# A change to a kernel

A Trainium2 kernel in raw Bass. Each change is traced through the code before it is run; then its result is given, and at the end why.

## The inputs

From the reference program:

~~~python
D_MODEL = 1024
BATCH = 1
SEQ = 256
DEPTH = 1
HEAD_DIM = 64
N_HEADS_DIL = 8
N_HEADS_MOBA = 8
N_HEADS_SELF = N_HEADS_DIL + N_HEADS_MOBA
DIL_WIDTH = N_HEADS_DIL * HEAD_DIM
MOBA_WIDTH = N_HEADS_MOBA * HEAD_DIM
MIX_WIDTH = DIL_WIDTH + MOBA_WIDTH
DILATION_PAIRS = ((128, 1), (512, 4), (2048, 16))
MOBA_BLOCK = 256
MOBA_TOPK = 3
MOBA_QCHUNK = 16
N_BUCKETS = 32
MAX_DISTANCE = 2048
N_MEM = 256
N_HEADS_MEM = 4
HEAD_DIM_MEM = D_MODEL // N_HEADS_MEM
D_FF = 2816
CONV_WIDTH = 3
EPS = 1e-6
NEG_INF = -1e30
DEPTH_2 = 2
GRID_W = 64
CTX_LEN = 256
N_Q_HEADS = 8
N_KV_HEADS = 2
GQA_GROUP = N_Q_HEADS // N_KV_HEADS
HEAD_DIM_2 = 128
ATTN_WIDTH = N_Q_HEADS * HEAD_DIM_2
KV_WIDTH = N_KV_HEADS * HEAD_DIM_2
ROPE_THETA = 10000.0
ROPE_FREQS = HEAD_DIM_2 // 4
Q_BLOCK = 128
ATTN_SCALE = 1.0 / math.sqrt(HEAD_DIM_2)
GMLP_WIDTH = D_MODEL
GMLP_GROUPS = 4
GMLP_GROUP_DIM = GMLP_WIDTH // GMLP_GROUPS
CHUNK = 128
CONV_WIDTH_2 = D_MODEL
CONV_KERNEL = 31
N_BRANCHES = 3
def setup_inputs(seed=0):
    out = dict(first_inputs(seed))
    for name, value in second_inputs(seed + 1).items():
        if name != "x":
            out[name + "_2"] = value
    return out
def setup_inputs(seed=0):
    import zlib
    import numpy as np
    out = dict(_drawn_inputs(seed))
    spreads = {}
    factors = {'g_out_dil': 4.975,
     'g_out_moba': 4.935,
     'g_cross': 8.0,
     'g_mem': 8.0,
     'g_ffn': 4.575,
     'conv_b': 6.783,
     'ctx_2': 2.95,
     'q_norm_g_2': 8.0,
     'k_norm_g_2': 8.0,
     'conv_b_2': 7.782,
     'conv_norm_b_2': 8.0}
    for name, (base, spread) in spreads.items():
        noise = np.random.default_rng([zlib.crc32(name.encode()), seed]).standard_normal(out[name].shape)
        drawn = base * np.exp(spread * noise) if base else spread * noise
        out[name] = __import__('jax').numpy.asarray(drawn.astype(out[name].dtype))
    for name, factor in factors.items():
        out[name] = (out[name] * factor).astype(out[name].dtype)
    return out
~~~

## The kernel

This version passes the check below. Parts that the changes do not touch are left out, as marked.

~~~python
import math
from contextlib import ExitStack
import numpy as np
import concourse.bass as bass
from concourse import mybir
F32 = mybir.dt.float32
F32R = mybir.dt.float32r
I32 = mybir.dt.int32
ALU = mybir.AluOpType
ACT = mybir.ActivationFunctionType
AX = mybir.AxisListType
P = 128
S = 256
D = 1024
KT = D // P
NQ = 4
NW = 512
RING, LEAD = 5, 2
# ... lines 19 to 29 left out
Q_OFF, K_OFF = 0, 1024
# ... lines 31 to 34 left out
class Step:
    def __init__(self, kind, after=None, **args):
        self.kind, self.after = kind, after or {}
        self.of = args.get("of")
        self.l, self.s, self.h, self.g = args.get("l"), args.get("s"), args.get("h"), args.get("g")
        self.c, self.j, self.half = args.get("c"), args.get("j"), args.get("half")
        self.res, self.xn, self.src, self.dst = args.get("res"), args.get("xn"), args.get("src"), args.get("dst")
        self.slot, self.own, self.out = args.get("slot"), args.get("own"), args.get("out")
        self.scale, self.shift, self.imm, self.banks = (args.get(k) for k in ("scale", "shift", "imm", "banks"))
        self.ready, self.wait, self.tab, self.tk = (args.get(k) for k in ("ready", "wait", "tab", "tk"))
        self.rq, self.rk, self.gv, self.gu = (args.get(k) for k in ("rq", "rk", "gv", "gu"))
# ... lines 46 to 51 stand in the diff
        self.evac, self.w, self.n0, self.typ = (args.get(k) for k in ("evac", "w", "n0", "typ"))
        self.k0, self.nk, self.cols, self.units, self.aux = (args.get(k) for k in ("k0", "nk", "cols", "units", "aux"))
def toeplitz_constants():
    d = np.arange(384) - (P - 1)
# ... lines 56 to 75 left out
def make_plan():
    jobs = []
    def job(evac, w, n0, typ, slot, k0=0, nk=KT, n=NW, ready=None, **args):
        units = {8: [[0, 1], [2, 3], [4, 5], [6, 7]], 6: [[0, 1], [2, 3], [4], [5]],
                 "low": [[0], [1], [2], [3]], "high": [[4], [5], [6], [7]]}[nk]
        jb = Step("job", evac=evac, w=w, n0=n0, typ=typ, slot=slot, k0=k0, nk=nk, cols=n, units=units,
                             ready=ready or {}, aux=[[], [], [], []], **args)
        jobs.append(jb)
        return jb
    def put(jb, q, kind, **args):
        p = Step(kind, **args)
        jb.aux[q].append(p)
        return p
# ... lines 89 to 92 left out
    def transposed(jb, q, src, slot, ready, scale=None, shift=None, imm=1.0, banks=(0, 1, 2, 3)):
        return put(jb, q, "T", src=src, slot=slot, scale=scale, shift=shift, imm=imm, banks=banks,
                   after={"pe": ready})
    def ada_group(*places, solo=False, early=False):
        for jb, q in places:
            jb.aux[q].insert(len(jb.aux[q]) if early else 0, Step("ada", solo=solo, early=early or solo))
# ... lines 99 to 105 stand in the diff
    j_qa.ready = u
    j_qa.first, j_qa.aux[0] = [j_qa.aux[0][:1], [], j_qa.aux[0][1:], []], []
    put(j_qa, 1, "pp_c")
    j_ka = job("cp", "w_in", 512, "W", 0, ready=u, dst=("qT", 1))
# ... lines 110 to 114 left out
    j_va.after = {"act": [("pp_cols2", None, 0, 1)]}
    j_qb = job("cp", "w_in", 1536, "W", 0, ready=u, dst=("RA", 0))
    j_qb.after = {"act": [("t_pe", t_m, 4, 4)]}
# ... lines 118 to 123 left out
    j_vm0.after = {"act": [("pn_xn", st_m, 2, 2)]}
# ... lines 125 to 128 left out
        for i, (jb, q) in enumerate(slots):
# ... lines 130 to 143 left out
        ada_group(*odd[4 * i:4 * i + 4], solo=True)
    y_ready = {0: [("yn_lo", None, 0, 1)], 2: [("yn_lo", None, 0, 2)]}
    j_oa = [job("res", "w_out", n * NW, "A", 2, nk="low", ready={0: y_ready[0]}, res="x") for n in range(2)]
# ... lines 147 to 154 stand in the diff
    j_q0 = job("cp", "w_q", 0, "W", 0, ready=quarters(t_c), dst=("qT", 0))
    j_q1 = job("cp", "w_q", 512, "W", 0, dst=("qT", 1))
    j_ma = [job("res", "w_o", n * NW, "A", 1, nk="low", res="x") for n in range(2)]
    j_mb = [job("res", "w_o", n * NW, "A", 1, nk="high", res="x") for n in range(2)]
# ... lines 159 to 171 left out
    for half, jbs in enumerate((j_ma, j_mb)):
        for jb in jbs:
            jb.ready = {2 * i: [("ma_lo", mas[2 * half + i], 1, 1)] for i in range(2)}
# ... lines 175 to 181 stand in the diff
        slot = 1 + (c // 2) % 2
        gj = job("cgate", "w_gate", c * NW, "W", 0, n=n, ready=quarters(t_f), c=c)
        uj = job("up", "w_up", c * NW, "W", 0, n=n, c=c, out=slot)
        uj.gate = gj
        return uj
    def down(k, ups, nk):
        r = {0: [("up_lo", ups[0], 1, 1)], 2: [("up_lo", ups[1], 1, 1)]}
        jbs = []
        for n in range(2):
            jbs.append(job("res", "w_down", n * NW, "A", 1 + k % 2, k0=k * KT, nk=nk, ready=r, res="x"))
        return jbs
    def mods(jb, jt, l, s):
# ... lines 194 to 200 stand in the diff
    d0 = down(0, ups[0:2], 8)
    ups += [gate_up(c) for c in range(4, 6)]
    ada_group(*[(jb, q) for jb in d0 for q in (1, 3)])
    mods(ups[4], ups[5].gate, 0, "c")
# ... lines 205 to 212 stand in the diff
    CONV_AT = {"x": [0, 0, 1, 2, 1, 3, 3, 0, 3, 4, 5, 5, 6, 6, 6, 6], "c": [2, 2, 0, 2, 1, 3, 3, 0, 2, 4, 4, 6, 6, 5, 6, 5]}
    CONV_PE_AT = [(name, q) for name in ("gate2", "gate3", "branch2") for q in range(3)]
    def glu_jobs(l, t_h, slot, half):
        a = job("glu_a", f"win{l}", CG_OFF + half * NW, "W", slot, half=half, ready=quarters(t_h))
        return a, job("glu_g", f"win{l}", CG_OFF + D + half * NW, "W", slot, half=half, of=a)
    def mixer(l, s, t_h, slots, tab=None, kvc=None, first=None):
# ... lines 219 to 241 left out
        ba, bg, co = pair(0, "attn", a_), pair(1, "gmlp", b_), pair(2, "conv", b_)
# ... lines 243 to 254 left out
        kv.after = {"act": [("gl_o", gg0, 1, 1)]}
        rk = put(q0, 0, "rk", of=kv, s=s, tab=tab)
        q0.after = {"act": [("rk_done", rk, 1, 1)]}
        tk = put(q1, 2, "tk", of=rk, own=own)
        rq0 = put(q1, 0, "rq", of=q0, s=s, tab=tab)
        q1.after = {"act": [("rq_done", rq0, 1, 1)]}
        tq0 = put(ga1, 1, "tq", of=rq0, banks=(0, 1))
        rq1 = put(gg1, 0, "rq", of=q1, s=s, tab=tab)
        ga1.after = {"act": [("tk_pe", tk, 1, 1)]}
        gg1.after = {"act": [("rq_done", rq1, 1, 1)]}
# ... lines 265 to 286 left out
        ba[0].ready = ba[1].ready = {q: [("at_lo", at[2 * q + 1], 1, 1)] for q in range(NQ)}
# ... lines 288 to 295 left out
        ba[0].after = {"dve": [("sp_done", sp, 1, 1)]}
# ... lines 297 to 319 left out
        wo[0].ready = {q: [lo_of(t1 if q < 2 else t2, q + 1)] for q in range(NQ)}
        wo[0].after = {"dve": [("ln_lo", lo[1], 1, 1)]}
        return J, co, wo
    def ffn(l, s, host, wait, slot, qs=(0, 1, 2), jt=None):
# ... lines 324 to 330 stand in the diff
        def up2(c):
            f1.append(f10 if f10 and c == 0 else job("relu2", f"ff1{l}", c * NW, "W", i_, c=c, out=(o1, o2)[(c // 2) % 2], ready=quarters(t)))
        def dn(k):
            rr = {0: [("r2_lo", f1[2 * k], 1, 1)], 2: [("r2_lo", f1[2 * k + 1], 1, 1)]}
# ... lines 335 to 349 left out
    t_next = prenorm(d1[1], 2, d2[0], 2, 0, "c", 0, "RA", 0, [("ctx_in", None, 0, 16), ("cp_done", j_q0, 1, 1)])
# ... lines 351 to 358 left out
    t_next = prenorm(co[0], 0, wo[0], 3, 0, "x", 0, "qT", 2, [("fin_x", None, 0, 1)])
# ... lines 360 to 368 left out
    po_x = put(f10, 0, "po", res="x", wait=wo[1])
# ... lines 370 to 376 left out
    po_c = Step("po", res="c", wait=last_f2)
# ... lines 378 to 381 left out
    mods(f2[2], f2[3], 1, "x")
    t_c1 = prenorm(f2[4], 0, f2[5], 0, 1, "c", 0, "RA", 2, po=po_c)
    kvc = job("kv", "win1", K_OFF, "A", 2, ready=quarters(t_c1), own=0)
# ... lines 385 to 391 stand in the diff
    t = ffn(1, "x", f10, wo[1], 1, (0, 0, 0))
    f1, f2 = mlp_jobs(1, "x", t, (1, 0, 2), f10)
    tail = [Step("po", res="x", wait=f2[-1])]
    assert sum(p.kind == "ada" for jb in jobs for q in jb.aux for p in q) == LAYERS * 12 * NQ
    count = {}
    frees = dict(cp="cp_done", q="q_cp", kv="kv_cp", res="res_done", gelu="ge_out", glu_a="gl_a", glu_g="gl_th",
                 gate="ga_th", branch="br_out", relu2="r2_relu", acc0="ac_cp", acc="ac_add", accy="y_cp", ycp="y_cp",
                 cgate="cg_cp", up="up_mul")
    bank = {}
    def number(x, kind):
        x.n = count.get(kind, 0)
        count[kind] = x.n + 1
# ... lines 404 to 409 left out
    for jb in jobs + [None]:
        for p in ([x for q in (jb.first if jb is jobs[0] else []) + jb.aux for x in q] if jb else tail):
# ... lines 412 to 417 left out
            elif k in ("final", "gv_norm"):
                p.gb = gb_count
                gb_reader = {"final": ("fin_x", None, 0, 1), "gv_norm": ("gn_done", p, 1, 1)}[k]
            elif k == "T":
                assert 3 not in p.banks or not ad_open
# ... lines 423 to 428 stand in the diff
                    use(p, (3,), ("ad_cp", None, 0, p.n // NQ + 1))
                elif p.solo:
                    ad_adds += 1
# ... lines 432 to 501 left out
    for i, jb in enumerate(jobs):
        jb.i = i
        jb.two_back = jobs[i - 2] if i >= 2 else None
    units = [(jb, q) for jb in jobs for q in range(NQ)]
    stream = []
    for i, (jb, q) in enumerate(units):
        stream.append((jb, q))
        if i >= LEAD:
            host, host_q = units[i - LEAD]
            stream += [(p, None) for p in host.aux[host_q] if p.kind == "ada"]
    for at, (x, q) in enumerate(stream):
        if q is None:
            x.at = at
        else:
            x.at = [*x.at, at] if q else [at]
# ... lines 517 to 531 stand in the diff
    return i if x is None else x.n * per + i
def build(nc, A, out):
    jobs, tail, stream = make_plan()
    with ExitStack() as ctx:
        def sb(name, shape, dt=F32):
            return ctx.enter_context(nc.sbuf_tensor(name, shape, dt))
        sem = {n: ctx.enter_context(nc.semaphore(n)) for n in SEMS}
# ... lines 539 to 541 left out
        used = [ctx.enter_context(nc.semaphore(f"unit_used{q}")) for q in range(NQ)]
# ... lines 543 to 548 left out
        res = {"x": sb("xres", [P, 2 * D]), "c": sb("cres", [P, 2 * D])}
        RA, RB = sb("RA", [P, 2 * D]), sb("RB", [P, 2 * D])
        qT = sb("qT", [P, 8 * S])
# ... lines 552 to 557 left out
        GB = sb("GB", [P, D])
# ... lines 559 to 568 left out
        st = sb("st", [P, 16, 16])
        den = sb("den", [P, 64])
        tabT = sb("tabT", [N_BUCKETS, HEADS1])
        gps = ctx.enter_context(nc.psum_tensor("gps", [P, 2, 2 * NW], F32))
        aps = ctx.enter_context(nc.psum_tensor("aps", [P, 4, NW], F32))
        mod_dram = nc.dram_tensor("mod_dram", [LAYERS, 4, 6 * D], F32)
        grow_dram = nc.dram_tensor("grow_dram", [LAYERS, 2, 2, D], F32)
        toep_dram = nc.dram_tensor("toep_dram", [HEADS1, 384], F32)
        flat = {"RA": RA, "RB": RB, "qT": qT, "Yc": Yc, "xres": res["x"], "cres": res["c"]}
        def rows(t):
            return t[:, :].rearrange("p (m d) -> p m d", m=2)
# ... lines 580 to 582 left out
        bias = kvb[:, :, :].rearrange("p a b -> p (a b)")[:, 0:2 * 4 * S].rearrange("p (g h j) -> p g h j", g=2, h=4)
# ... lines 584 to 598 left out
        def wait(eng, *events):
            for e in events:
                eng.wait_ge(sem[e[0]], value(e))
        def ev(name, x, per=1, i=1):
            return (name, x, per, i)
# ... lines 604 to 615 left out
        def tiles(ap, a):
            return ap.rearrange("p (a b) -> p a b", a=a)
# ... lines 618 to 635 left out
                        sp.wait_ge(sem["ad_used"], prev.n + 1)
# ... lines 637 to 645 left out
            sp.wait_ge(sem["out_st"], 32)
        @block.gpsimd
        def _(pool):
# ... lines 649 to 694 left out
                pool.wait_ge(sem["ad_st"], 64 * 12 * (p.l + 1))
# ... lines 696 to 731 left out
                    pool.wait_ge(sem["po_x"], 2 * p.po_before)
# ... lines 733 to 735 left out
            def ada(p):
                if p.j == NQ - 1:
                    pool.wait_ge(sem["ad_add"], p.adds) if p.solo else pool.wait_ge(sem["ad_cp"], p.n // NQ + 1)
# ... lines 739 to 741 left out
                                           stage[32 * h + v:32 * h + v + 65:64, :]).then_inc(sem["ad_st"], 16)
            stages = dict(wsT=ws_load, ada=ada, toep=toep, ba=ba, ctx_load=ctx_load, modfin=modfin, modT=mod_t, gb=gb, tab=tab)
# ... lines 744 to 749 left out
        def _(pe):
# ... lines 751 to 754 left out
            def pp_c(p):
# ... lines 756 to 773 left out
                pe.wait_ge(sem["rb_in"], 48)
                mm(aps[0:HEADS1, 3, 0:384], tabT[:], OH, start=True, stop=True).then_inc(sem["tp_pe"], 1)
            def T(p):
# ... lines 777 to 783 stand in the diff
                        t = nc.tensor.transpose(aps[:, b, i * S + m * P:i * S + m * P + P],
                                                src[:, m, (2 * b + i) * P:(2 * b + i + 1) * P], ident[:])
                    if m:
                        t.then_inc(sem["t_pe"], t_step(p, b))
            def ba(p):
                free(p)
                wait(pe, *p.ready)
# ... lines 791 to 797 left out
            def baT(p):
# ... lines 799 to 804 left out
            def baV(p):
# ... lines 806 to 815 left out
            def ada(p):
# ... lines 817 to 825 left out
                t.then_inc(sem["ad_used"], 1)
# ... lines 827 to 833 left out
            def ma(p):
# ... lines 835 to 948 left out
            stages = dict(pp_c=pp_c, pp=pp, pp2=pp2, ada=ada, toep=toep, T=T, ba=ba, baT=baT, baV=baV, ynM=yn_sum, ma=ma, maT=maT, maV=maV,
                          modT=mod_t, tq=tq, tk=tk, at=at, atT=atT, atV=atV, spatial=spatial, wsT=ws_t,
                          diag_mm=diag_mm, ln_mu=ln_mu, ln_var=ln_var)
            def unit(jb, q):
# ... lines 953 to 958 left out
                for i, k in enumerate(ks):
                    first, last = q == 0 and i == 0, q == NQ - 1 and i == len(ks) - 1
# ... lines 961 to 974 left out
                t.then_inc(used[q], 1)
# ... lines 976 to 984 left out
        def _(act):
            A_ = nc.scalar.activation
            steps = [0]
            def link(ins):
                steps[0] += 1
                ins.then_inc(sem["act_step"], 1)
                act.wait_ge(sem["act_step"], steps[0])
            def squares(src, junk, line, name):
# ... lines 993 to 1004 stand in the diff
            def T(p):
                if p.scale:
                    wait(act, ("pp_cols", None, 0, 1) if p.scale[0] == "C1" else ("mf_c", None, 0, MODS[p.scale[1:3]] + 1))
                for b in p.banks:
                    wait(act, ev("t_pe", p, 4, b + 1))
                    if p.scale:
                        for i in range(2):
                            k = 2 * b + i
                            t = A_(ohi[:, p.slot, k, :], aps[:, b, i * S:(i + 1) * S], ACT.Identity,
                                   scale=column(p.scale, k), bias=column(p.shift, k) if p.shift else 0.0)
                    else:
                        t = A_(ohi[:, p.slot, 2 * b:2 * b + 2, :], tiles(bank(b), 2), ACT.Copy, scale=p.imm)
                    t.then_inc(sem["t_hi"], t_step(p, b))
            def pp_c(p):
                act.wait_ge(sem["pp_pc"], 1)
                A_(csb[:, 0, :], aps[:, 3, 0:16], ACT.Tanh, scale=0.5).then_inc(sem["pp_th"], 1)
            def ba(p):
                d0 = 16 + (p.n % 2) * 16
                for hh in range(2):
                    wait(act, ev("ba_nm", p, 2, hh + 1))
                    for m in range(2):
                        x = Pb[:, hh, 0:P] if m == 0 else Pb[:, hh, P:3 * P]
                        t = A_(x, x, ACT.Exp, bias=den[:, d0 + 2 * hh + m:d0 + 2 * hh + m + 1],
                               accum_out=den[:, d0 + 4 + 2 * hh + m:d0 + 5 + 2 * hh + m])
                    t.then_inc(sem["ba_p"], 1)
            def baT(p):
# ... lines 1031 to 1035 left out
            def baV(p):
                wait(act, ev("ba_pv", p.of))
                A_(RB[:, p.of.g * S:(p.of.g + 1) * S], aps[:, 0, 0:S], ACT.Copy).then_inc(sem["ba_y"], 1)
            def yn_squares(p):
# ... lines 1040 to 1046 left out
            def yn_hi(p):
                y = RB[:, p.half * 4 * S:(p.half + 1) * 4 * S]
                act.wait_ge(sem["yn_y"], p.half + 1)
                A_(ohi[:, p.slot, 4 * p.half:4 * p.half + 4, :], tiles(y, 4), ACT.Copy).then_inc(sem["yn_hi"], 1)
            def ma(p):
# ... lines 1052 to 1055 left out
                for m in range(2):
                    t = A_(Pb[:, m, 0:S], aps[:, 0, m * S:(m + 1) * S], ACT.Exp, scale=HD_MEM ** -0.5,
                           bias=den[:, d0 + 2 + m:d0 + 3 + m], accum_out=den[:, d0 + 4 + m:d0 + 5 + m])
# ... lines 1059 to 1106 left out
            def gv_sq(p):
                wait(act, ev("ge_out", p.gv[p.half]))
                j = slice(p.half * NW, (p.half + 1) * NW)
                for m in range(2):
                    A_(rows(RB)[:, m, j], rows(RA)[:, m, j], ACT.Square,
                       accum_out=st[:, 6, 2 * p.half + m:2 * p.half + m + 1]).then_inc(sem["gn_ss"], 1)
            def conv0(p):
                wait(act, ev("gl_o", p.job))
                for k in range(4 * p.half, 4 * p.half + 4):
                    t = A_(Yc[:, k * S:(k + 1) * S], GLP[:, k, 0:S], ACT.Identity, scale=CW[:, p.l, k:k + 1],
                           bias=C2[:, 44 * p.l + 32 + k:44 * p.l + 33 + k])
                t.then_inc(sem["cv_first"], 1)
            def diag(p):
# ... lines 1120 to 1122 left out
                for i in range(4):
                    t = A_(Pb[:, p.n % 2, i * P:(i + 1) * P], ident[:], ACT.Copy,
                           scale=CW[:, p.l, p.tap * KT + 4 + i:p.tap * KT + 5 + i])
                t.then_inc(sem["dg_ready"], 1)
            def ln_mu(p):
                wait(act, ev("ln_d", p), p.rb_free)
                A_(RB[:], Yc[:], ACT.Square).then_inc(sem["ln_sq"], 1)
            def ln_out(p):
                wait(act, ev("ln_n", p.of, 2, p.half + 1))
                half = slice(p.half * 4 * S, (p.half + 1) * 4 * S)
                for k in range(4 * p.half, 4 * p.half + 4):
                    y = Yc[:, k * S:(k + 1) * S]
                    t = A_(y, y, ACT.Identity, scale=C2[:, 44 * p.l + 16 + k:44 * p.l + 17 + k],
                           bias=C2[:, 44 * p.l + 24 + k:44 * p.l + 25 + k])
                link(t)
                A_(RB[:, half], Yc[:, half], ACT.Tanh, scale=0.5).then_inc(sem["ln_th"], 1)
                wait(act, ev("ln_r", p))
                A_(ohi[:, p.slot, 4 * p.half:4 * p.half + 4, :], tiles(RB[:, half], 4), ACT.Copy,
                   scale=0.5).then_inc(sem["ln_hi"], 1)
            def ada(p):
                if p.j == (0 if p.solo else NQ - 1):
                    act.wait_ge(sem["ad_used"], p.n + 1)
# ... lines 1145 to 1151 stand in the diff
                return p.kind in ("conv0", "diag") or p.kind == "ada" and not p.early
            def cp(jb, g):
                name, c = jb.dst
                if name == "cres":
# ... lines 1156 to 1160 left out
                t.then_inc(sem["cp_done"], 1)
            def q_rows(jb, g):
                A_(rows(RA)[:, :, jb.c * NW:(jb.c + 1) * NW], tiles(g, 2), ACT.Copy)
                A_(TT[:, 0, :], g, ACT.Square).then_inc(sem["q_cp"], 1)
            def kv_rows(jb, g):
# ... lines 1166 to 1168 left out
                A_(tiles(AB[:, 2 * S:4 * S], 2), gt[:, :, 0:S], ACT.Square).then_inc(sem["kv_cp"], 1)
            def gelu(jb, g):
                link(A_(TT[:, 0, :], g, ACT.Square))
                A_(TT[:, 0, :], TT[:, 0, :], ACT.Copy, scale=GELU_A * GELU_B, bias=GELU_A).then_inc(sem["ge_sq"], 1)
# ... lines 1173 to 1177 left out
            def glu_g(jb, g):
                A_(TT[:, 1, :], g, ACT.Tanh, scale=0.5).then_inc(sem["gl_th"], 1)
            def gate(jb, g):
                A_(AB[:] if jb.n % 2 == 0 else TT[:, 1, :], g, ACT.Tanh, scale=0.5).then_inc(sem["ga_th"], 1)
            def relu2(jb, g):
                t_ = TT[:, jb.n % 2, :]
                if jb.n:
                    act.wait_ge(sem["r2_lo"], jb.n - 1) if jb.n > 1 else None
                A_(t_, g, ACT.Relu).then_inc(sem["r2_relu"], 1)
            def relu2_hi(jb, g):
                t_ = TT[:, jb.n % 2, :]
                wait(act, ev("r2_sq", jb))
                k = (jb.c % 2) * 4
                A_(ohi[:, jb.out, k:k + 4, :], tiles(t_, 4), ACT.Copy).then_inc(sem["r2_hi"], 1)
            def acc0(jb, g):
# ... lines 1193 to 1198 stand in the diff
                if jb.po_before:
# ... lines 1200 to 1206 stand in the diff
                n = jb.cols // P
                if jb.n:
                    act.wait_ge(sem["cg_s"], jb.n)
                A_(GLP[:, 0:n, PAD2:PAD2 + S], tiles(g[:, 0:n * S], n), ACT.Copy).then_inc(sem["cg_cp"], 1)
            def cgate_tanh(jb, g):
                n = jb.cols // P
                wait(act, ev("cg_v", jb))
                A_(TT[:, 1, 0:n * S], Yc[:, 0:n * S], ACT.Tanh, scale=0.5).then_inc(sem["cg_t"], 1)
            def up(jb, g):
                n = jb.cols // P
                wait(act, ev("up_mul", jb))
                k = (jb.c % 2) * 4
                A_(ohi[:, jb.out, k:k + n, :], tiles(TT[:, 0, 0:n * S], n), ACT.Copy, scale=0.5).then_inc(sem["up_hi"], 1)
            evacs = dict(cp=cp, q=q_rows, kv=kv_rows, gelu=gelu, glu_a=glu_a, glu_g=glu_g, gate=gate, relu2=relu2, acc0=acc0,
                         ycp=ycp, accy=accy, cgate=cgate)
            second = dict(gelu=gelu_tanh, relu2=relu2_hi, cgate=cgate_tanh, up=up)
            def split(jb, q):
                at = jb.at[q]
                act.wait_ge(loaded[at % RING], 16 * (at // RING + 1))
                if jb.i:
                    act.wait_ge(used[q], jb.i)
# ... lines 1228 to 1233 left out
            for jb in jobs + [None]:
# ... lines 1235 to 1237 left out
                for q in range(NQ):
# ... lines 1239 to 1241 left out
                    if q == NQ - 1 and jb.evac in evacs:
                        act.wait_ge(used[NQ - 1], jb.i + 1)
                        wait(act, *jb.after.get("act", []))
# ... lines 1245 to 1247 left out
                    if q == NQ - 1 and jb.evac in second:
                        act.wait_ge(used[NQ - 1], jb.i + 1)
# ... lines 1250 to 1254 left out
        def _(dve):
            tt, ts, stt = nc.vector.tensor_tensor, nc.vector.tensor_scalar, nc.vector.scalar_tensor_tensor
            steps = [0]
            conv_ops = [0]
            def link(ins):
                steps[0] += 1
                ins.then_inc(sem["dve_step"], 1)
# ... lines 1262 to 1268 stand in the diff
                link(stt(y, t, 1.5, y, ALU.add, ALU.mult))
# ... lines 1270 to 1290 stand in the diff
                wait(dve, *p.after["dve"])
                dve.wait_ge(sem["fin_ss"], 2)
                w = rms(4, 2, 1.0 / D)
                dve.wait_ge(sem["gb_in"], 16 * p.gb)
# ... lines 1295 to 1297 left out
                t.then_inc(sem["fin_x"], 1)
            def po(p):
                wait(dve, p.wait.free)
# ... lines 1301 to 1307 stand in the diff
                    stt(x[:, m, :], y[:, m, :], w[:, m:m + 1], x[:, m, :], ALU.mult, ALU.add).then_inc(sem["po_x"], 1)
            def T(p):
                if p.scale:
                    wait(dve, ("pp_cols", None, 0, 1) if p.scale[0] == "C1" else ("mf_c", None, 0, MODS[p.scale[1:3]] + 1))
                for b in p.banks:
                    wait(dve, ev("t_hi", p, 4, b + 1))
# ... lines 1314 to 1328 left out
                    t.then_inc(sem["t_lo"], t_step(p, b))
            def pp_c(p):
# ... lines 1331 to 1335 left out
            def ada(p):
                if p.solo and p.j:
                    dve.wait_ge(sem["ad_used"], p.n + 1)
                    dve.wait_ge(sem["ad_cp"], p.n // NQ + 1)
                    if p.j > 1:
                        dve.wait_ge(sem["ad_add"], p.adds - 1)
                    tt(stage[:], stage[:], aps[:, 3, 0:S], ALU.add).then_inc(sem["ad_add"], 1)
# ... lines 1343 to 1355 left out
            def ba(p):
# ... lines 1357 to 1496 left out
                dve.wait_ge(sem["gb_in"], 16 * p.gb)
# ... lines 1498 to 1523 left out
            def ln_mu(p):
                wait(dve, ev("ln_mean", p))
                y = tiles(Yc[:], KT)
                tt(y, y, aps[:, 2, 0:S].unsqueeze(1).to_broadcast([P, KT, S]), ALU.subtract).then_inc(sem["ln_d"], 1)
            def ln_var(p):
# ... lines 1529 to 1532 left out
                for half in range(2):
                    y = tiles(Yc[:, half * 4 * S:(half + 1) * 4 * S], 4)
                    tt(y, y, r.unsqueeze(1).to_broadcast([P, 4, S]), ALU.mult).then_inc(sem["ln_n"], 1)
            def ln_out(p):
                half, ks = slice(p.half * 4 * S, (p.half + 1) * 4 * S), slice(4 * p.half, 4 * p.half + 4)
                wait(dve, ev("ln_th", p))
                stt(RB[:, half], RB[:, half], 1.0, Yc[:, half], ALU.add, ALU.mult).then_inc(sem["ln_r"], 1)
# ... lines 1540 to 1542 left out
            stages = dict(pn_stat=pn_stat, ada=ada, final=final, po=po, T=T, pp_c=pp_c, pp=pp, pp2=pp2, toep=toep, ba=ba, ynM=yn_scale, ynL=yn_lo, ma=ma,
                          maV=maV, modfin=modfin, modT=mod_t, rope=rope, rq=rq, rk=rk, at=at, atR=atR, atL=atL, gv_rms=gv_rms, gv_norm=gv_norm, spatial=spatial,
                          conv=conv, diag_add=diag_add, ln_mu=ln_mu, ln_var=ln_var, ln_out=ln_out)
            LATE = ("conv", "ynM", "diag_add", "rq", "rk", "gv_rms", "gv_norm", "final")
            def res_add(jb, g):
                dve.wait_ge(used[NQ - 1], jb.i + 1)
# ... lines 1549 to 1555 stand in the diff
                tt(t0, t0, g, ALU.mult).then_inc(sem["ge_z"], 1)
            def gelu_out(jb, g):
                wait(dve, ev("ge_t", jb))
                stt(rows(flat[jb.dst[0]])[:, :, jb.dst[1] * NW:(jb.dst[1] + 1) * NW], tiles(TT[:, 1, :], 2), 1.0, tiles(g, 2),
# ... lines 1560 to 1564 left out
            def branch(jb, g):
                dve.wait_ge(used[NQ - 1], jb.i + 1)
                wait(dve, ev("ga_th", jb.gate))
                gt = tiles(AB[:] if jb.gate.n % 2 == 0 else TT[:, 1, :], 2)
                x = rows(RA)[:, :, jb.j * NW:(jb.j + 1) * NW]
                if jb.first:
                    stt(x, gt, 1.0, tiles(g, 2), ALU.add, ALU.mult).then_inc(sem["br_out"], 1)
                else:
                    link(stt(tiles(TT[:, 0, :], 2), gt, 1.0, tiles(g, 2), ALU.add, ALU.mult))
                    dve.wait_ge(sem["br_out"], jb.n)
                    tt(x, x, tiles(TT[:, 0, :], 2), ALU.add).then_inc(sem["br_out"], 1)
            def relu2(jb, g):
                t_ = TT[:, jb.n % 2, :]
                wait(dve, ev("r2_relu", jb))
                tt(t_, t_, t_, ALU.mult).then_inc(sem["r2_sq"], 1)
            def relu2_lo(jb, g):
                t_ = TT[:, jb.n % 2, :]
                wait(dve, ev("r2_hi", jb), ev("r2_sq", jb))
                k = (jb.c % 2) * 4
                tt(olo[:, jb.out, k:k + 4, :], tiles(t_, 4), f32(ohi[:, jb.out, k:k + 4, :]), ALU.subtract).then_inc(sem["r2_lo"], 1)
            def acc(jb, g):
                dve.wait_ge(used[NQ - 1], jb.i + 1)
                wait(dve, ("ac_cp", jb.first_of, 1, 1))
                if jb.n:
# ... lines 1589 to 1601 stand in the diff
                gain(jb, tiles(g, 2))
            def accy(jb, g):
# ... lines 1604 to 1611 stand in the diff
                wait(dve, ev("cg_cp", jb))
                for tap in (2, 1, 0):
                    for i in range(n):
                        k = 4 * jb.c + i
# ... lines 1616 to 1623 left out
                t.then_inc(sem["cg_v"], 1)
            def cgate_silu(jb, g):
                n = jb.cols // P
                wait(dve, ev("cg_t", jb), ev("cg_v", jb))
                stt(AB[:, 0:n * S], TT[:, 1, 0:n * S], 1.0, Yc[:, 0:n * S], ALU.add, ALU.mult).then_inc(sem["cg_s"], 1)
            def up(jb, g):
                n = jb.cols // P
                dve.wait_ge(used[NQ - 1], jb.i + 1)
                wait(dve, ev("cg_s", jb.gate))
                t0 = TT[:, 0, 0:n * S]
                tt(t0, AB[:, 0:n * S], g[:, 0:n * S], ALU.mult).then_inc(sem["up_mul"], 1)
            def up_lo(jb, g):
                n = jb.cols // P
                t0 = TT[:, 0, 0:n * S]
                wait(dve, ev("up_hi", jb), ev("up_mul", jb))
                k = (jb.c % 2) * 4
                stt(olo[:, jb.out, k:k + n, :], tiles(t0, n), 0.5, f32(ohi[:, jb.out, k:k + n, :]), ALU.mult,
                    ALU.subtract).then_inc(sem["up_lo"], 1)
            evacs = dict(res=res_add, gelu=gelu, branch=branch, relu2=relu2, acc=acc, accy=accy, ycp=ycp, cgate=cgate, up=up)
            second = dict(gelu=gelu_out, relu2=relu2_lo, cgate=cgate_silu, up=up_lo, glu_g=glu_g)
            def split(jb, q):
                dve.wait_ge(hi_done[q], jb.i + 1)
                tt(part(wlo, jb, q), raw_part(jb, q), f32(part(whi, jb, q)), ALU.subtract).then_inc(lo_done[q], 1)
# ... lines 1647 to 1652 left out
            for jb in jobs + [None]:
                if jb is None:
                    po(tail[0])
                    break
                nxt = jobs[jb.i + 1] if jb.i + 1 < len(jobs) else None
                for q in range(NQ):
# ... lines 1659 to 1665 stand in the diff
                        split(nxt, q)
                    if q == NQ - 1 and jb.evac in second:
                        second[jb.evac](jb, psum_job(jb))
                    for p in jb.aux[q]:
# ... lines 1670 to 1676 left out
def views(t):
    A = {k: t[k] for k in ("rel_bias", "g_final", "onehot", "mask", "cos2", "sinpm")}
# ... lines 1679 to 1703 left out
~~~

## The check

Each version is built for the chip and then run in the instruction-level simulator with its race detector on. The run must end, and the outputs must be finite and agree with the reference within bounds. A version can fail by a data race, a semaphore race, a deadlock, NaN or inf, wrong values, a read of memory that it has not written, or a refusal by the build. The simulator fills memory that was never written with NaN and refuses most reads of bytes that still belong to an earlier tile.

## Change 1, to the kernel above

~~~diff
--- before.py
+++ after.py
@@ -46,6 +46,8 @@
         self.job, self.taps, self.rb_free = (args.get(k) for k in ("job", "taps", "rb_free"))
         self.tap, self.last = args.get("tap"), args.get("last")
         self.po = args.get("po")
+        self.front = False
+        self.share, self.early_half = args.get("share"), args.get("early_half")
         self.solo, self.early = args.get("solo"), args.get("early")
         self.then = []
         self.gate, self.first = args.get("gate"), args.get("first")
@@ -99,7 +101,7 @@
     def every(jbs, step=1):
         return [(jb, q) for jb in jbs for q in range(0, NQ, step)]
     j_qa = job("cp", "w_in", 0, "W", 0, dst=("qT", 0))
-    st_x = put(j_qa, 0, "pn_stat", res="x", xn="RB", after={"act": [("x_in", None, 0, 16)], "dve": [("x_in", None, 0, 16)]})
+    st_x = put(j_qa, 0, "pn_stat", res="x", xn="RB", share=True, after={"act": [("x_in", None, 0, 16)], "dve": [("x_in", None, 0, 16)]})
     put(j_qa, 0, "pp")
     t_x = transposed(j_qa, 0, "RB", 0, [("pn_xn", st_x, 2, 2)], scale=("C1", 0))
     u = quarters(t_x)
@@ -147,8 +149,11 @@
     j_ob = [job("res", "w_out", n * NW, "A", 2, nk="high", ready={0: y_ready[2]}, res="x") for n in range(2)]
     j_vm1 = job("cp", "w_kv", 1536, "A", 1, ready=um, dst=("cres", 1))
     ada_group(*[(jb, 1) for jb in j_oa + j_ob])
+    def half_squares(jb, wait_job):
+        return put(jb, 1, "pn_half", after={"act": [("res_done", wait_job, 1, 1)]})
     def cross_norm(col, jb, wait_job):
-        st = put(jb, 0, "pn_stat", res="x", xn="RB",
+        wait_job.front = True
+        st = put(wait_job, 3, "pn_stat", res="x", xn="RB", share=True, early_half=half_squares(wait_job, j_ob[0]),
                  after={"act": [("res_done", wait_job, 1, 1)], "dve": []})
         return transposed(jb, 2, "RB", 0, [("pn_xn", st, 2, 2)], scale=("C1", col))
     t_c = cross_norm(24, j_vm1, j_ob[1])
@@ -175,7 +180,7 @@
     ada_group(*every([j_q0, j_q1], 2))
     ada_group(*[(jb, 1) for jb in j_ma + j_mb])
     put(j_mb[0], 2, "ctx_load", after={"pool": [("ma_pv", mas[3], 1, 1)]})
-    st_f = Step("pn_stat", res="x", xn="RB", after={"act": [("res_done", j_mb[1], 1, 1)], "dve": []})
+    st_f = Step("pn_stat", res="x", xn="RB", share=True, early_half=half_squares(j_mb[1], j_mb[0]), after={"act": [("res_done", j_mb[1], 1, 1)], "dve": []})
     t_f = Step("T", src="RB", slot=0, scale=("C1", 32), shift=None, imm=1.0, banks=(0, 1, 2, 3), after={"pe": [("pn_xn", st_f, 2, 2)]})
     def gate_up(c):
         n = min(NW, FF1 - c * NW)
@@ -194,7 +199,8 @@
         m = put(jb, 0, "modfin", l=l, s=s)
         put(jt, 0, "modT", of=m)
     ups = [gate_up(c) for c in range(4)]
-    ups[0].gate.aux[0].append(st_f)
+    j_mb[1].aux[3].append(st_f)
+    j_mb[1].front = True
     ups[0].gate.aux[0].append(t_f)
     for u_ in ups[0:4]:
         ada_group(*[(jb, q) for jb in (u_.gate, u_) for q in (1, 3)])
@@ -205,8 +211,8 @@
     d1 = down(1, ups[2:4], 8)
     mods(d1[0], d1[1], 0, "x")
     d2 = down(2, ups[4:6], 6)
-    def prenorm(jb, q, jt, qt, l, s, which, xn, slot, wait=(), po=None):
-        st = put(jb, q, "pn_stat", res=s, xn=xn, after={"act": wait, "dve": wait}, po=po)
+    def prenorm(jb, q, jt, qt, l, s, which, xn, slot, wait=(), po=None, share=False):
+        st = put(jb, q, "pn_stat", res=s, xn=xn, after={"act": wait, "dve": wait}, po=po, share=share)
         return transposed(jt, qt, xn, slot, [("pn_xn", st, 2, 2)], scale=("gs", l, s, which), shift=("sh", l, s, which))
     CONV_NAMES = ["kv", "q0", "q1", "ga1", "gg1", "gv0", "gv1", "gu0", "gu1", "gate0", "gate1", "branch0", "branch1", "gate2",
                   "gate3", "branch2"]
@@ -324,7 +330,7 @@
         po = put(host, qs[0], "po", res=s, wait=wait)
         wait.then.append(po)
         put(host, qs[0], "gb", src=("grow", l, s, 1))
-        return prenorm(host, qs[1], jt or host, qs[2], l, s, 1, "RB", slot, po=po)
+        return prenorm(host, qs[1], jt or host, qs[2], l, s, 1, "RB", slot, po=po, share=True)
     def mlp_jobs(l, s, t, slots, f10=None):
         i_, o1, o2 = slots
         f1, f2 = [], []
@@ -385,7 +391,7 @@
     tab = put(f2[6], 0, "tab", l=1, s="x")
     po = put(kvc, 0, "po", res="x", wait=f2[-1])
     f2[-1].then.append(po)
-    t_next = prenorm(kvc, 1, kvc, 3, 1, "x", 0, "RB", 1, po=po)
+    t_next = prenorm(kvc, 1, kvc, 3, 1, "x", 0, "RB", 1, po=po, share=True)
     J, _, wo = mixer(1, "x", t_next, (1, 0, 2), tab, kvc)
     J["ga0"].aux[0].insert(0, kvc.aux[3].pop())
     f10 = job("relu2", "ff11", 0, "W", 1, c=0, out=0)
@@ -423,6 +429,8 @@
                 p.bank_free = {b: bank[b] for b in p.banks if b in bank}
                 for b in p.banks:
                     bank[b] = ("t_lo", p, 4, b + 1)
+            elif k == "pn_stat":
+                p.shares = count["shares"] = count.get("shares", 0) + bool(p.share)
             elif k == "ada":
                 p.l, p.c, p.j = p.n // (NQ * 12), p.n // NQ % 12, p.n % NQ
                 if p.j == 0:
@@ -517,15 +525,15 @@
     return jobs, tail, stream
 SEMS = """x_in m_in ctx_in pr_in pr_in2 c_in rb_in cst_in ident_ready ones_ready
 pp_pc pp_th pp_c4 pp_pe pp_cols pp_pe2 pp_cols2 tp_pe tp_r tp_st bias_in0 bias_in1
-pn_ss pn_xn t_pe t_hi t_lo
+pn_ss pn_r pn_xn pn_xa t_pe t_hi t_lo
 ba_s ba_sb ba_nm ba_p ba_pn ba_tp ba_pt ba_pv ba_y yn_sq yn_ss yn_ms yn_y yn_hi yn_lo
 ma_s ma_nm ma_p ma_pn ma_tp ma_pt ma_pv ma_hi ma_lo
-cp_done res_done cg_cp cg_v cg_t cg_s up_mul up_hi up_lo ad_used ad_cp ad_add ad_st fin_ss fin_x
+cp_done res_m0 res_done cg_cp cg_v cg_t cg_s up_mul up_hi up_lo ad_used ad_cp ad_add ad_st fin_ss fin_x
 mf_in mf_sum mf_pe mf_c mf_r mf_st gb_in q_cp kv_cp gqk_in rq_done rk_done tq_pe tq_cp tk_pe tk_cp
 at_s at_nb at_p at_r at_pn at_tp at_pt at_pv at_hi at_lo
 ge_sq ge_z ge_t ge_out gl_a gl_th gl_o gn_ss gn_done sp_pe sp_done
 ln_mean ln_d ln_sq ln_vs ln_n ln_th ln_r ln_hi ln_lo ga_th br_out cv_first cv_done dg_ready dg_used dg_add ws_in ws_pe ws_cp
-r2_relu r2_sq r2_hi r2_lo ac_cp ac_add y_add y_sq y_cp po_x out_st
+r2_relu r2_sq r2_hi r2_lo ac_cp ac_add y_add y_sq y_m1 y_cp po_x out_st
 act_step dve_step""".split()
 def value(e):
     name, x, per, i = e
@@ -777,7 +785,10 @@
                 src = rows(flat[p.src])
                 for b, m in [(b, m) for b in p.banks for m in range(2)]:
                     for name, x, per, i in p.after["pe"]:
-                        wait(pe, ev(name, x, 2, m + 1) if name == "pn_xn" else ev(name, x, per, i))
+                        if name == "pn_xn" and x.share and m:
+                            pe.wait_ge(sem["pn_xa"], x.shares)
+                        else:
+                            wait(pe, ev(name, x, 2, m + 1) if name == "pn_xn" else ev(name, x, per, i))
                     if m == 0 and b in p.bank_free:
                         wait(pe, p.bank_free[b])
                     for i in range(2):
@@ -993,12 +1004,26 @@
                 for m in range(2):
                     A_(junk[:, m, :], src[:, m, :], ACT.Square, accum_out=st[:, line, m:m + 1]).then_inc(sem[name], 1)
             def pn_stat(p):
-                wait(act, *p.after["act"])
+                if p.early_half:
+                    act.wait_ge(sem["res_m0"], p.early_half.n + 1)
+                else:
+                    wait(act, *p.after["act"])
                 x, junk = rows(res[p.res]), rows(flat[p.xn])
+                j = slice(NW, D) if p.early_half else slice(0, D)
                 for m in range(2):
+                    if p.early_half and m:
+                        wait(act, *p.after["act"])
                     if p.po:
                         wait(act, ev("po_x", p.po, 2, m + 1))
-                    A_(junk[:, m, :], x[:, m, :], ACT.Square, accum_out=st[:, p.n % 2, m:m + 1]).then_inc(sem["pn_ss"], 1)
+                    A_(junk[:, m, j], x[:, m, j], ACT.Square, accum_out=st[:, p.n % 2, m:m + 1]).then_inc(sem["pn_ss"], 1)
+                if p.share:
+                    act.wait_ge(sem["pn_r"], p.shares)
+                    A_(junk[:, 1, :], x[:, 1, :], ACT.Identity, scale=st[:, 7 + p.n % 2, 1:2], bias=0.0).then_inc(sem["pn_xa"], 1)
+            def pn_half(p):
+                wait(act, *p.after["act"])
+                x, junk = rows(res["x"]), rows(RB)
+                for m in range(2):
+                    A_(junk[:, m, 0:NW], x[:, m, 0:NW], ACT.Square, accum_out=st[:, 14, 2 * (p.n % 2) + m:2 * (p.n % 2) + m + 1])
             def final(p):
                 wait(act, *p.after["act"])
                 squares(rows(res["x"]), rows(RB), 4, "fin_ss")
@@ -1145,7 +1170,7 @@
                     if p.n >= NQ:
                         act.wait_ge(sem["ad_st"], 64 * (p.n // NQ))
                     A_(stage[:], aps[:, 3, 0:S], ACT.Copy).then_inc(sem["ad_cp"], 1)
-            stages = dict(pn_stat=pn_stat, ada=ada, final=final, T=T, pp_c=pp_c, ba=ba, baT=baT, baV=baV, ynS=yn_squares, ynL=yn_hi, ma=ma,
+            stages = dict(pn_stat=pn_stat, pn_half=pn_half, ada=ada, final=final, T=T, pp_c=pp_c, ba=ba, baT=baT, baV=baV, ynS=yn_squares, ynL=yn_hi, ma=ma,
                           maT=maT, maV=maV, wsT=wsT_, tq=tq, tk=tk, atE=atE, atS=atS, atT=atT, atH=atH, gv_sq=gv_sq,
                           conv0=conv0, diag=diag, ln_mu=ln_mu, ln_out=ln_out)
             def late(p):
@@ -1193,6 +1218,10 @@
                 A_(rows(RB)[:, :, jb.j * NW:(jb.j + 1) * NW], tiles(g, 2), ACT.Copy).then_inc(sem["ac_cp"], 1)
             def sum_squares(jb, src):
                 for m in range(2):
+                    if jb.evac == "accy":
+                        act.wait_ge(sem["y_add"], 2 * jb.n + m + 1)
+                    elif m:
+                        act.wait_ge(sem["y_m1"], jb.n + 1)
                     A_(Pb[:, m, :], src[:, m, :], ACT.Square,
                        accum_out=st[:, 5, 2 * jb.j + m:2 * jb.j + m + 1]).then_inc(sem["y_sq"], 1)
             def ycp(jb, g):
@@ -1200,7 +1229,6 @@
                     act.wait_ge(sem["po_x"], 2 * jb.po_before)
                 sum_squares(jb, tiles(g, 2))
             def accy(jb, g):
-                act.wait_ge(sem["y_add"], jb.n + 1)
                 act.wait_ge(sem["po_x"], 2 * jb.po_before)
                 sum_squares(jb, rows(RB)[:, :, jb.j * NW:(jb.j + 1) * NW])
             def cgate(jb, g):
@@ -1262,7 +1290,7 @@
                 dve.wait_ge(sem["dve_step"], steps[0])
             def f32(x):
                 return x.bitcast(F32)
-            def rsqrt(y, x, t, out=None):
+            def rsqrt(y, x, t, out=None, ready=None):
                 link(ts(y.bitcast(I32), x.bitcast(I32), -0.5, MAGIC, ALU.mult, ALU.add))
                 link(tt(t, y, y, ALU.mult))
                 link(stt(t, t, -0.5, x, ALU.mult, ALU.mult))
@@ -1270,21 +1298,32 @@
                 link(tt(t, y, y, ALU.mult))
                 link(tt(t, t, x, ALU.mult))
                 link(stt(t, t, -10.0 / 3.0, t, ALU.add, ALU.mult))
-                link(stt(y if out is None else out, t, 5.0, y, ALU.add, ALU.mult))
-            def rms(line, n, scale, out_scale=1.0, out=None):
+                last = stt(y if out is None else out, t, 5.0, y, ALU.add, ALU.mult)
+                if ready:
+                    last.then_inc(sem["pn_r"], 1)
+                    dve.wait_ge(sem["pn_r"], ready)
+                else:
+                    link(last)
+            def rms(line, n, scale, out_scale=1.0, out=None, ready=None):
                 a = st[:, line, 0:n]
                 w = st[:, 7 + line, :]
                 k = CUBIC / out_scale ** 2
                 link(ts(a, a, scale * k, EPS * k, ALU.mult, ALU.add))
-                rsqrt(w[:, 0:n], a, w[:, 8:8 + n], out)
+                rsqrt(w[:, 0:n], a, w[:, 8:8 + n], out, ready)
                 return w
             def pn_stat(p):
                 wait(dve, *p.after["dve"])
                 if p.po:
                     wait(dve, ev("po_x", p.po, 2, 2))
                 wait(dve, ev("pn_ss", p, 2, 2))
-                w = rms(p.n % 2, 2, 1.0 / D)
+                if p.early_half:
+                    e = 2 * (p.early_half.n % 2)
+                    link(tt(st[:, p.n % 2, 0:2], st[:, p.n % 2, 0:2], st[:, 14, e:e + 2], ALU.add))
+                w = rms(p.n % 2, 2, 1.0 / D, ready=p.shares if p.share else None)
                 x, y = rows(res[p.res]), rows(flat[p.xn])
+                if p.share:
+                    ts(y[:, 0, :], x[:, 0, :], w[:, 0:1], None, ALU.mult).then_inc(sem["pn_xn"], 2)
+                    return
                 for m in range(2):
                     ts(y[:, m, :], x[:, m, :], w[:, m:m + 1], None, ALU.mult).then_inc(sem["pn_xn"], 1)
             def final(p):
@@ -1301,7 +1340,7 @@
                 dve.wait_ge(sem["y_sq"], 4 * (p.n + 1))
                 link(tt(st[:, 5, 0:2], st[:, 5, 0:2], st[:, 5, 2:4], ALU.add))
                 w = rms(5, 2, 1.0 / D)
-                x, y = rows(res[p.res]), rows(RB)
+                x, y = rows(res[p.res]), rows(flat[gained(p.wait)])
                 if p.n and p.res == "x":
                     dve.wait_ge(sem["po_x"], 2 * p.n)
                 for m in range(2):
@@ -1549,7 +1588,12 @@
                 x = rows(res[jb.res])[:, :, jb.n0:jb.n0 + NW]
                 if jb.n:
                     dve.wait_ge(sem["res_done"], jb.n)
-                tt(x, x, tiles(g, 2), ALU.add).then_inc(sem["res_done"], 1)
+                if jb.front:
+                    for m in range(2):
+                        t = tt(x[:, m, :], x[:, m, :], tiles(g, 2)[:, m, :], ALU.add)
+                        t.then_inc(sem["res_m0"], 1) if m == 0 else t.then_inc(sem["res_done"], 1)
+                else:
+                    tt(x, x, tiles(g, 2), ALU.add).then_inc(sem["res_done"], 1)
             def gelu(jb, g):
                 t0 = TT[:, 0, :]
                 wait(dve, ev("ge_sq", jb))
@@ -1589,13 +1633,20 @@
                     dve.wait_ge(sem["ac_add"], jb.n)
                 y = rows(RB)[:, :, jb.j * NW:(jb.j + 1) * NW]
                 tt(y, y, tiles(g, 2), ALU.add).then_inc(sem["ac_add"], 1)
+            def gained(jb):
+                return "RB" if jb.evac == "ycp" else "qT"
             def gain(jb, src):
                 j = slice(jb.j * NW, (jb.j + 1) * NW)
                 dve.wait_ge(sem["gb_in"], 16 * jb.gb)
-                for m in range(2):
-                    dve.wait_ge(sem["y_sq"], 2 * jb.y + m + 1)
-                    t = tt(rows(RB)[:, m, j], src[:, m, :], GB[:, j], ALU.mult)
-                t.then_inc(sem["y_cp"], 1)
+                y = rows(flat[gained(jb)])
+                if jb.evac == "ycp":
+                    dve.wait_ge(used[NQ - 1], jb.i + 1)
+                    tt(y[:, 1, j], src[:, 1, :], GB[:, j], ALU.mult).then_inc(sem["y_m1"], 1)
+                    dve.wait_ge(sem["y_sq"], 2 * jb.y + 1)
+                    tt(y[:, 0, j], src[:, 0, :], GB[:, j], ALU.mult).then_inc(sem["y_cp"], 1)
+                else:
+                    tt(y[:, 0, j], src[:, 0, :], GB[:, j], ALU.mult)
+                    tt(y[:, 1, j], src[:, 1, :], GB[:, j], ALU.mult).then_inc(sem["y_cp"], 1)
                 for p in jb.then:
                     po(p)
             def ycp(jb, g):
@@ -1604,8 +1655,9 @@
                 dve.wait_ge(used[NQ - 1], jb.i + 1)
                 y = rows(RB)[:, :, jb.j * NW:(jb.j + 1) * NW]
                 wait(dve, ("ac_add", jb.before, 1, 1))
-                tt(y, y, tiles(g, 2), ALU.add).then_inc(sem["y_add"], 1)
-                dve.wait_ge(sem["y_add"], jb.n + 1)
+                for m in range(2):
+                    tt(y[:, m, :], y[:, m, :], tiles(g, 2)[:, m, :], ALU.add).then_inc(sem["y_add"], 1)
+                dve.wait_ge(sem["y_add"], 2 * (jb.n + 1))
                 gain(jb, y)
             def cgate(jb, g):
                 n = jb.cols // P
@@ -1659,7 +1711,7 @@
                     for p in jb.aux[q]:
                         if p.kind in stages and p.kind not in LATE and not (p.kind == "po" and p in p.wait.then):
                             stages[p.kind](p)
-                    if q == NQ - 1 and jb.evac in evacs:
+                    if q == (NQ - 2 if jb.front else NQ - 1) and jb.evac in evacs:
                         wait(dve, *jb.after.get("dve", []))
                         evacs[jb.evac](jb, psum_job(jb))
                     if nxt:
~~~

### Trace

1. The hunks, in order.
 - `Step` gains `front`, `share` and `early_half`.
 - `st_x` becomes shared.
 - `half_squares` and `cross_norm` put a `pn_half` at quarter 1 and a `pn_stat` at quarter 3 of `j_ob[1]`. `st_f` moves the same way into `j_mb[1]`.
 - The `prenorm` calls in `ffn` and at `kvc` become shared.
 - Numbering adds `p.shares`. New semaphores are `pn_r`, `pn_xa`, `res_m0` and `y_m1`.
 - PE `T` waits `pn_xa` for m=1.
 - ACT `pn_stat` squares half the columns when `early_half` is set, and scales row block 1 itself. `pn_half` writes `RB` columns 0:512 and `st` line 14.
 - `sum_squares` gets new waits, and ACT's `accy` drops its own `y_add` wait.
 - DVE `rsqrt`/`rms` take `ready`, and `pn_stat` splits its work.
 - `po` reads `flat[gained(...)]`. `res_add` splits by m and `gain` changes order. `accy` gains go to `qT`.
 - Front jobs evacuate at quarter 2.

2. Numbering of shares. `p.shares = count["shares"] = count.get("shares", 0) + bool(p.share)` gives 1 for the first shared `pn_stat`, 2 for the next, and leaves the count alone for unshared ones. `pn_r` and `pn_xa` each rise once per shared stage, so `wait_ge(sem["pn_r"], p.shares)` and `wait_ge(sem["pn_xa"], x.shares)` match trip by trip. `pn_xn` still totals 2 per stage, through `then_inc(sem["pn_xn"], 2)`. Is an increment of 2 legal on a compute engine? The Trainium skill's quick reference says compute semaphores go by 1. The printed `t.then_inc(sem["t_lo"], t_step(p, b))` passes a variable step on the same engine, though its values are not printed. A small doubt remains. Only DVE raises `pn_xn`, so no foreign increment can satisfy its waits.

3. Shared `pn_stat`, traced for `st_x` (n=0, shares=1). ACT squares m=0 and m=1 into `RB` and raises `pn_ss` to 2. DVE waits for 2, computes w, raises `pn_r` to 1 and waits on it itself, so its own read of `w[:, 0:1]` is ordered. ACT waits `pn_r` 1 and reads `st[:, 7, 1:2]`, which is `w[:, 1:2]` of line 0. It overwrites its own junk in `RB[:, 1, :]`, which `pn_ss` already showed finished. DVE writes only `y[:, 0, :]`. PE takes m=0 after `pn_xn` ≥ 1 and m=1 after `pn_xa` ≥ 1. The writes are disjoint and both are waited on.

4. Can a later DVE write of `x` overtake the new ACT read of `x[:, 1, :]`? Residual updates after `st_x` come from jobs downstream of `t_x` on PE. PE passed `pn_xa` before those transposes, and `res_add` begins with `dve.wait_ge(used[NQ - 1], jb.i + 1)`. The same chain holds for `t_c`, `t_f` and the MLP ones. Line `7 + p.n % 2` is reused two stages on, after a later `pn_ss` from the same ACT queue, and the skill calls ScalarE's queue strict FIFO.

5. Front jobs: does DVE wait at quarter 2 for PE work that needs DVE later? `res_add` for `j_ob[1]` waits `used[3]`. The weights of `j_ob[1]` were split in the previous job's loop (`split(nxt, q)`), so PE unit 3 needs no later split. The printed plan puts only `pn_stat`, not a PE stage, in quarter 3. DVE then does `split(nxt, 2)`, which needs ACT's quarter-2 split, issued before ACT's quarter-3 `pn_stat` if the hidden ACT loop keeps the DVE loop's order. ACT then waits `res_m0`, which has been raised. No cycle appears.

6. `res_m0` values: `pn_half` n is 0 in `j_ob[1]` and 1 in `j_mb[1]`, giving waits of 1 and 2, with exactly two front jobs. In `res_add`, m=0 raises `res_m0` and m=1 raises `res_done`. ACT squares x[:,0,512:1024] after the first and x[:,1,512:1024] after `p.after["act"]`. Columns 0:512 are final after `j_ob[0]` or `j_mb[0]`, which is what `half_squares` waits for. The two sums meet in `tt(st[:, p.n % 2, 0:2], ..., st[:, 14, e:e + 2], ALU.add)`, linked, with e = 0 then 2.

7. Does the early junk in `RB` destroy live data? At `j_ob[1]`, `RB` held the attention output. `j_ob` has `ready={0: y_ready[2]}`, which is `yn_lo` ≥ 2, so both halves were consumed before `j_ob[0]` finished, and `res_done` of `j_ob[0]` follows. At `j_mb[1]`, `ma_lo` of `mas[2]` and `mas[3]` precedes `j_mb[0]`, and `t_c` was consumed earlier still. `pn_half` has no increment, but the later `pn_ss` comes from the same in-order queue. Whether any left-out line uses `st` line 14 cannot be seen; printed `rms` lines 0, 1, 4 and 5 map to 7, 8, 11 and 12.

8. `ycp` and PSUM banks. `gps` is `[P, 2, 2 * NW]`, so each m of `g` is 512 fp32, one 2 KiB bank. At first ACT reads m=0 while DVE reads m=1. After `y_m1` ACT reads m=1, and after `y_sq` ≥ 2y+1 DVE reads m=0. The bank swap is guarded both ways.

9. `y_cp` no longer implies that ACT's m=1 square is over. Can PE refill that bank two jobs on? The `y_cp` wait alone would allow it. Job i+2 also needs its weight split. The DVE split waits `hi_done[q]`, and ACT's split of job i+2 is issued during job i+1, behind the square of job i on the strict FIFO. The PE product using `wlo` follows that, so the bank is protected transitively. The PE wait itself is among left-out lines.

10. `accy`. DVE adds per m, raising `y_add` to 2n+1 and 2n+2; ACT waits `2 * jb.n + m + 1`. The gain now writes `qT` while ACT reads `RB`: no overlap, so dropping the `y_sq` wait is sound. `po` still waits `y_sq` ≥ 4(n+1) before touching `st` line 5, and `RB` is rewritten only after that. `po` reads `flat[gained(p.wait)]`, the same name the gain wrote, in 2 × 1024 columns of `qT`.

11. Is `qT` free during the final down projections? Its printed uses are queries, keys and one `prenorm` source, consumed by PE before the MLP. For `kvc`, `f2[-1].then.append(po)` drains it at once; the tail `po` reads it with nothing following. `po_c`'s exact placement is left out. `gained` is defined below `po` but in the same function, before any call.

12. Startup: ACT now blocks in `first[0]` on `pn_r`. A cycle would need DVE to split quarter 0 before running `first[0]`; that loop is left out, and nothing printed shows such an order.

13. Forecast: no fault follows from printed lines. The riskiest new access is ACT's m=1 PSUM square after an early `y_cp`, closed by `dve.wait_ge(hi_done[q], jb.i + 1)` behind ACT's queue. Remaining doubt lies in the hidden `qT` lifetimes, `st` line 14 and the startup order. A pass is expected.

Verdict before the run: it passes the check (chance of passing: 80 in 100).

### Result

The version passed the check.

## Why change 1 passed

A near version failed with a data race:

~~~text
PsumBankConflict: PSUM bank conflict (core 0): DVE READ(gps) and the earlier Activation READ(gps) both use PSUM bank 2, partitions 0-31, and nothing orders them: the earlier instruction is Activation instruction #597 and engine DVE is only synchronized with Activation instructions through #596.
Prior Instruction I-16755 : ACT Activation wait:S[unit_used3]>=62 out=[dt.float32@Pb_set:[[1024, 128], [1, 512]], dt.float32@st_set+80:[[256, 128], [1, 1]]] in=[dt.float32@gps_set+1024:[[2048, 128], [1, 512]], 0, 1, 0] func=ActivationFunctionType.Square  update:S[y_sq]++1
[cut]
~~~

From that version to this one (the hunks that bear on the fault; 6 others are left out):

~~~diff
--- before.py
+++ after.py
@@ -526,10 +529,10 @@
 ba_s ba_sb ba_nm ba_p ba_pn ba_tp ba_pt ba_pv ba_y yn_sq yn_ss yn_ms yn_y yn_hi yn_lo
 ma_s ma_nm ma_p ma_pn ma_tp ma_pt ma_pv ma_hi ma_lo
-cp_done res_done cg_cp cg_v cg_t cg_s up_mul up_hi up_lo ad_used ad_cp ad_add ad_st fin_ss fin_x
+cp_done res_m0 res_done cg_cp cg_v cg_t cg_s up_mul up_hi up_lo ad_used ad_cp ad_add ad_st fin_ss fin_x
 mf_in mf_sum mf_pe mf_c mf_r mf_st gb_in q_cp kv_cp gqk_in rq_done rk_done tq_pe tq_cp tk_pe tk_cp
 at_s at_nb at_p at_r at_pn at_tp at_pt at_pv at_hi at_lo
 ge_sq ge_z ge_t ge_out gl_a gl_th gl_o gn_ss gn_done sp_pe sp_done
 ln_mean ln_d ln_sq ln_vs ln_n ln_th ln_r ln_hi ln_lo ga_th br_out cv_first cv_done dg_ready dg_used dg_add ws_in ws_pe ws_cp
-r2_relu r2_sq r2_hi r2_lo ac_cp ac_add y_add y_sq y_cp po_x out_st
+r2_relu r2_sq r2_hi r2_lo ac_cp ac_add y_add y_sq y_m1 y_cp po_x out_st
 act_step dve_step""".split()
 def value(e):
@@ -1213,4 +1221,6 @@
                     if jb.evac == "accy":
                         act.wait_ge(sem["y_add"], 2 * jb.n + m + 1)
+                    elif m:
+                        act.wait_ge(sem["y_m1"], jb.n + 1)
                     A_(Pb[:, m, :], src[:, m, :], ACT.Square,
                        accum_out=st[:, 5, 2 * jb.j + m:2 * jb.j + m + 1]).then_inc(sem["y_sq"], 1)
@@ -1624,11 +1639,16 @@
                 j = slice(jb.j * NW, (jb.j + 1) * NW)
                 dve.wait_ge(sem["gb_in"], 16 * jb.gb)
-                for m in range(2):
-                    t = tt(rows(flat[gained(jb)])[:, m, j], src[:, m, :], GB[:, j], ALU.mult)
-                t.then_inc(sem["y_cp"], 1)
+                y = rows(flat[gained(jb)])
+                if jb.evac == "ycp":
+                    dve.wait_ge(used[NQ - 1], jb.i + 1)
+                    tt(y[:, 1, j], src[:, 1, :], GB[:, j], ALU.mult).then_inc(sem["y_m1"], 1)
+                    dve.wait_ge(sem["y_sq"], 2 * jb.y + 1)
+                    tt(y[:, 0, j], src[:, 0, :], GB[:, j], ALU.mult).then_inc(sem["y_cp"], 1)
+                else:
+                    tt(y[:, 0, j], src[:, 0, :], GB[:, j], ALU.mult)
+                    tt(y[:, 1, j], src[:, 1, :], GB[:, j], ALU.mult).then_inc(sem["y_cp"], 1)
                 for p in jb.then:
                     po(p)
             def ycp(jb, g):
-                dve.wait_ge(used[NQ - 1], jb.i + 1)
                 gain(jb, tiles(g, 2))
             def accy(jb, g):
~~~

The easiest place to break is `gain` on a `ycp` job, where ACT squares and DVE multiplies read the same two PSUM banks of `gps`. By the PSUM skill page, ScalarE and VectorE reads of one bank and quadrant may not overlap, even at different addresses.

In the near version `gain` took m=0 first with no wait on `y_sq`. In the message, ACT's square of m=0 carries only the wait for the matmul. The message fits: `unit_used3]>=62` gives job 61, the odd buffer. `gps_set+1024` is that buffer's m=0, bank 2, and the square writes `st_set+80`, line 5. DVE was synchronized only through #596, and the square is #597. The DVE instruction is cut from the message, but `gain` of that `ycp` job reads bank 2 only in its m=0 multiply.

This version starts DVE on `src[:, 1, :]` while ACT squares m=0. Before taking m=0, DVE runs `dve.wait_ge(sem["y_sq"], 2 * jb.y + 1)`. Before squaring m=1, ACT runs `act.wait_ge(sem["y_m1"], jb.n + 1)`, raised by DVE's m=1 multiply. Each bank therefore passes from one engine to the other under a semaphore. In the `accy` branch both engines read `RB`, which is SBUF, so dropping the `y_sq` wait there collides with nothing in PSUM.

The trace in hindsight. The forecast was right. Step 8 decided it: it found both guards of the bank swap, the ones the near version lacked. 

Steps 5, 9 and 12 leaned on left-out lines: ACT's loop, PE's wait before reusing a bank, and the startup loop. Step 7 could not see every use of `st` line 14, nor step 11 every use of `qT`. Step 13 ranked the reuse after `y_cp` as riskiest, while the near run broke at the read-read pair of step 8.

The pass settles, for the simulator, step 2's doubt over the `pn_xn` increment of 2 and the hidden lifetimes. It says nothing about the chip.

To carry over. When a change lets ScalarE and VectorE read the same PSUM result in parallel, check that each bank is handed over by a semaphore in both directions, because two reads of one bank and quadrant also collide.
